# A change to a kernel

A Trainium2 kernel in Tile. Each change is traced through the code before it is run; then its result is given, and at the end why.

## The inputs

From the reference program:

~~~python
D_MODEL = 1024
BATCH = 1
SEQ = 512
DEPTH = 2
DEC_BATCH = 1
DEC_SEQ = 64
PAST_LEN = 512
CHUNK = 64
N_A_LAYERS = DEPTH // 2
N_B_LAYERS = DEPTH - N_A_LAYERS
CONV_WIDTH = 31
CONV_STATE = CONV_WIDTH - 1
N_HEADS = 16
HEAD_DIM = D_MODEL // N_HEADS
N_KV_HEADS = 4
GROUP = N_HEADS // N_KV_HEADS
D_FF = -(-8 * D_MODEL // (3 * 256)) * 256
Q_BLOCK = 128
EPS = 1e-6
kernel_name = "yoco_conformer_conv_stick_breaking_stream_step"
_drawn_inputs = setup_inputs
def setup_inputs(seed: int = 0) -> dict:
    key = jax.random.key(seed)
    ks = jax.random.split(key, 24)
    f32 = jnp.float32
    D, HD, KVD = D_MODEL, N_HEADS * HEAD_DIM, N_KV_HEADS * HEAD_DIM
    def nrm(k, shape, scale):
        return jax.random.normal(k, shape, f32) * scale
    def gain(k, shape):
        return 1.0 + 0.05 * jax.random.normal(k, shape, f32)
    return {
        "x_prompt": nrm(ks[0], (BATCH, SEQ, D), 1.0),
        "x_sample": nrm(ks[1], (DEC_BATCH, DEC_SEQ, D), 1.0),
        "state_conv": nrm(ks[2], (N_A_LAYERS, DEC_BATCH, CONV_STATE, D), 0.5),
        "cache_k": nrm(ks[3], (DEC_BATCH, PAST_LEN, N_KV_HEADS, HEAD_DIM), 1.0),
        "cache_v": nrm(ks[4], (DEC_BATCH, PAST_LEN, N_KV_HEADS, HEAD_DIM), 1.0),
        "a_norm_g": gain(ks[5], (N_A_LAYERS, D)),
        "conv_w_in": nrm(ks[6], (N_A_LAYERS, D, 2 * D), D ** -0.5),
        "conv_b_in": nrm(ks[7], (N_A_LAYERS, 2 * D), 0.02),
        "conv_w_dw": nrm(ks[8], (N_A_LAYERS, CONV_WIDTH, D), CONV_WIDTH ** -0.5),
        "conv_b_dw": nrm(ks[9], (N_A_LAYERS, D), 0.02),
        "conv_ln_g": gain(ks[10], (N_A_LAYERS, D)),
        "conv_ln_b": nrm(ks[11], (N_A_LAYERS, D), 0.02),
        "conv_w_out": nrm(ks[12], (N_A_LAYERS, D, D), D ** -0.5),
        "conv_b_out": nrm(ks[13], (N_A_LAYERS, D), 0.02),
        "kv_norm_g": gain(ks[14], (D,)),
        "w_kv": nrm(ks[15], (D, 2 * KVD), D ** -0.5),
        "b_norm_g": gain(ks[16], (N_B_LAYERS, D)),
        "w_q": nrm(ks[17], (N_B_LAYERS, D, HD), D ** -0.5),
        "w_o": nrm(ks[18], (N_B_LAYERS, HD, D), HD ** -0.5),
        "ffn_norm_g": gain(ks[19], (DEPTH, D)),
        "ffn_w_gu": nrm(ks[20], (DEPTH, D, 2 * D_FF), D ** -0.5),
        "ffn_w_down": nrm(ks[21], (DEPTH, D_FF, D), D_FF ** -0.5),
        "final_norm_g": gain(ks[22], (D,)),
    }
def setup_inputs(seed=0):
    import zlib
    import numpy as np
    out = dict(_drawn_inputs(seed))
    spreads = {}
    factors = {'conv_ln_b': 4.063, 'b_norm_g': 5.208}
    for name, (base, spread) in spreads.items():
        noise = np.random.default_rng([zlib.crc32(name.encode()), seed]).standard_normal(out[name].shape)
        drawn = base * np.exp(spread * noise) if base else spread * noise
        out[name] = __import__('jax').numpy.asarray(drawn.astype(out[name].dtype))
    for name, factor in factors.items():
        out[name] = (out[name] * factor).astype(out[name].dtype)
    return out
~~~

## The kernel

This version passes the check below. Parts that the changes do not touch are left out, as marked.

~~~python
import concourse.bass as bass
from concourse import mybir
F32 = mybir.dt.float32
F32R = mybir.dt.float32r
AF = mybir.ActivationFunctionType
ALU = mybir.AluOpType
P = 128
D = 1024
NC = D // P
SEQ = 512
DEC = 64
T = SEQ + DEC
HA = 288
W = 31
CS = W - 1
HALVES = ((0, HA), (HA, T - HA))
PAST = 512
DFF = 2816
NF = DFF // P
EPS = 1e-6
NEG = -1e30
PRIO = 300
UW = CS + SEQ + CS + DEC
YW = UW - CS
HY = 304
YO = 512 - HY
O0 = 512 - HA
KW = SEQ + 64 + PAST + DEC
V_AG, V_BIN, V_BDW, V_LNG, V_LNB, V_BOUT = 0, 8, 24, 32, 40, 48
# ... lines 30 to 37 stand in the diff
    def __init__(self, nc, pool, srcs, ahead_load=3, ahead_cast=1):
        self.nc, self.pool, self.srcs = nc, pool, srcs
        self.al, self.ac = ahead_load, ahead_cast
        self.raw, self.cast, self.nl, self.nhi, self.ncast, self.pos = {}, {}, 0, 0, 0, 0
    def _load(self):
        ap, n = self.srcs[self.nl]
        t = self.pool.tile([P, 1024], F32, name=f"wr{self.nl}", tag="wr", bufs=3)
        self.nc.sync.dma_start(t[:, :n], ap)
        self.raw[self.nl] = (t, n)
        self.nl += 1
    def _cast_hi(self):
        i = self.nhi
        while self.nl <= i:
            self._load()
        t, n = self.raw[i]
        hi = self.pool.tile([P, 1024], F32R, name=f"wh{i}", tag="wh", bufs=2)
        self.nc.scalar.activation(hi[:, :n], t[:, :n], AF.Copy)
        self.cast[i] = hi
        self.nhi += 1
    def _cast_lo(self):
        i = self.ncast
        t, n = self.raw.pop(i)
        hi = self.cast[i]
        lo = self.pool.tile([P, 1024], F32R, name=f"wl{i}", tag="wl", bufs=2)
        self.nc.vector.tensor_tensor(lo[:, :n], t[:, :n], hi.bitcast(F32)[:, :n], op=ALU.subtract)
        self.cast[i] = (hi, lo)
        self.ncast += 1
    def hi_to(self, i):
        while self.nhi <= min(i, len(self.srcs) - 1):
            self._cast_hi()
    def start(self):
        for _ in range(self.al):
            self._load()
    def cast_to(self, i):
        while self.ncast <= min(i, len(self.srcs) - 1):
            self.hi_to(self.ncast)
            self._cast_lo()
    def next(self, ahead=None):
        i = self.pos
        self.pos += 1
        self.cast_to(i + (self.ac if ahead is None else ahead))
# ... lines 79 to 84 stand in the diff
    PSUM = bass.MemoryType.PSUM
    ctx = ExitStack()
    base = ctx.enter_context(tc.tile_pool(name="base", bufs=1))
    wpool = ctx.enter_context(tc.tile_pool(name="wpool", bufs=1))
    xpool = ctx.enter_context(tc.tile_pool(name="xpool", bufs=1))
    def flat(ap):
        return ap.rearrange("p k n -> p (k n)")
    srcs = []
    for c in range(NC):
        srcs += [(w_in[NC + c], 1024), (w_in[c], 1024)]
    def gu_srcs(l, ms):
        return [(gu[l, m + o], 1024) for m in ms for o in (0, NF)]
    def down_srcs(l):
# ... lines 98 to 104 left out
    ws = Weights(nc, wpool, srcs)
    h_all = base.tile([P, NC, T], F32, name="h")
    h = [h_all[:, c, :] for c in range(NC)]
    vecs = base.tile([P, NV], F32, name="vecs")
# ... lines 109 to 113 left out
    for _ in range(2):
        ws._load()
    ones = base.tile([P, P], F32, name="ones")
    nc.gpsimd.memset(ones, 1.0)
    ident = base.tile([P, P], F32, name="ident")
    nc.gpsimd.affine_select(ident, ones, pattern=[[-1, P]], compare_op=ALU.is_equal, fill=0.0, base=0, channel_multiplier=1)
    eps = base.tile([P, 1], F32, name="eps")
# ... lines 121 to 128 left out
    def col(i):
        return vecs[:, i : i + 1]
# ... lines 131 to 140 left out
    def bcast(cs, rc, blocks, o, r):
        nb = len(blocks)
        dg = base.tile([P, 5, P], F32, name="dg", tag="sq")
        nc.vector.tensor_tensor(
            dg[:, :nb, :], ident.unsqueeze(1).to_broadcast([P, nb, P]), rc[:, :nb].unsqueeze(2).to_broadcast([P, nb, P]), op=ALU.mult
        )
        b0 = blocks[0]
        for i, tb in enumerate(blocks):
            nc.tensor.matmul(cs[:, o + tb - b0 : o + tb - b0 + P], ones, dg[:, i, :], start=True, stop=True)
        nc.scalar.activation(r, cs[:, o : o + r.shape[1]], AF.Copy)
    class Norm:
        def __init__(self, name, split=NC - 1):
            self.name, self.split = name, split
            self.parts = [base.tile([P, T], F32, name=f"ss{i}_{name}", tag=f"ssum{i}") for i in range(2)]
        def add(self, c):
            i = int(c >= self.split)
            acc = self.parts[i]
            if c in (0, self.split):
                nc.scalar.activation(acc, h[c], AF.Square)
                return
            t = base.tile([P, T], F32, name=f"sq_{self.name}{c}", tag="sq")
            nc.scalar.activation(t, h[c], AF.Square)
            eng = nc.vector if i else nc.gpsimd
            eng.tensor_tensor(acc, acc, t, op=ALU.add)
        def rstd(self, pst):
            r = base.tile([P, T], F32, name=f"r_{self.name}", tag="r")
            cs = pst.tile([P, 1024], F32, name=f"cs_{self.name}", tag="st")
            self.rc = base.tile([P, 5], F32, name=f"rc_{self.name}", tag="rc", bufs=2)
# ... lines 169 to 171 left out
    def split_h(c, g):
        hi, lo = (xpool.tile([P, T], F32R, name=f"x{p}{c}", tag=f"x{p}{c}") for p in "hl")
        last_act[0] = nc.scalar.activation(hi, h[c], AF.Copy, scale=col(g + c))
        nc.vector.scalar_tensor_tensor(lo, h[c], col(g + c), hi.bitcast(F32), op0=ALU.mult, op1=ALU.subtract)
        return hi, lo
    def by_half(x):
        return [tuple(t[:, a : a + w] for t in x) for (a, w) in HALVES]
    def mm(dst, wt, xs, first=True, last=True, ks=None):
        hi, lo = wt
# ... lines 181 to 190 left out
    def full(ps):
        return [ps[:, O0 + a : O0 + a + w] for (a, w) in HALVES]
    def ps_tile(pool, name):
        return pool.tile([P, 1024], F32, name=name, tag="mm")
    def gate_up(l, m, xs, r, pool):
        pg = ps_tile(pmm, f"pg{l}_{m}")
# ... lines 197 to 199 left out
        nc.scalar.activation(t1, t1, AF.Silu)
        pu = ps_tile(pmm, f"pu{l}_{m}")
        mm(full(pu), ws.next(), xs)
        t2 = tmp.tile([P, T], F32, name=f"t2_{l}_{m}", tag="t", bufs=3)
        nc.vector.tensor_tensor(t2, pu[:, O0 : O0 + T], r, op=ALU.mult)
        nc.vector.tensor_tensor(t2, t2, t1, op=ALU.mult)
        ah = pool.tile([P, T], F32R, name=f"ah{l}_{m}", tag=f"ah{m}")
        al = pool.tile([P, T], F32R, name=f"al{l}_{m}", tag=f"al{m}")
        nc.scalar.activation(ah, t2, AF.Copy)
        nc.vector.tensor_tensor(al, t2, ah.bitcast(F32), op=ALU.subtract)
        return (ah, al)
    def down_proj(l, acts, g_next, nrm_next):
        xt2 = []
        for m in range(NC):
            pd = ps_tile(pmm, f"pd{l}_{m}")
            for i, (a, b) in enumerate(DK):
                mm(full(pd), ws.next(), acts[a:b], first=(i == 0), last=(i == 2))
            nc.vector.tensor_tensor(h[m], pd[:, O0 : O0 + T], h[m], op=ALU.add)
            if g_next is not None:
                xt2.append(split_h(m, g_next))
            nrm_next.add(m)
# ... lines 221 to 539 stand in the diff
            nrm.add(m)
    with ExitStack() as s0:
        pmm = s0.enter_context(tc.tile_pool(name="pmm0", bufs=3, space=PSUM))
        pst = s0.enter_context(tc.tile_pool(name="pst0", bufs=1, space=PSUM))
        tmp = s0.enter_context(tc.tile_pool(name="tmp0", bufs=1))
        ap = s0.enter_context(tc.tile_pool(name="act0", bufs=1))
        r = nrm.rstd(pst)
        acts = [by_half(gate_up(0, m, xs, r, ap)) for m in range(NF)]
        nrm = Norm("kv")
        xt = down_proj(0, acts, V_KVG, nrm)
        xs = [by_half(x) for x in xt]
    s_att = ExitStack()
    att = s_att.enter_context(tc.tile_pool(name="att", bufs=1))
    kst = [att.tile([P, KW], F32R, name=f"kst{g}") for g in range(4)]
    vh, vl = [], []
    for b in range(9):
        for lst, nm in ((vh, "vh"), (vl, "vl")):
            t = att.tile([P, 384], F32R, name=f"{nm}{b}")
            nc.gpsimd.memset(t.bitcast(F32).rearrange("p (t s d) -> p t s d", t=2, s=3)[:, :, 1, :], 0.0)
            lst.append(t)
    qf = [att.tile([P, SEQ], F32, name=f"qf{j}") for j in range(NC)]
# ... lines 561 to 583 left out
    with ExitStack() as s0:
        pmm = s0.enter_context(tc.tile_pool(name="pmm2", bufs=3, space=PSUM))
        pst = s0.enter_context(tc.tile_pool(name="pst2", bufs=1, space=PSUM))
# ... lines 587 to 590 left out
        for t in range(2):
# ... lines 592 to 596 left out
            pk = ps_tile(pmm, f"pk{t}")
# ... lines 598 to 617 left out
        for i, tb in enumerate(BLK):
# ... lines 619 to 635 left out
        xs = [by_half(split_h(c, V_BG)) for c in range(NC)]
# ... lines 637 to 642 left out
    with ExitStack() as s0:
        pz = s0.enter_context(tc.tile_pool(name="pz", bufs=5, space=PSUM))
        pav = s0.enter_context(tc.tile_pool(name="pav", bufs=1, space=PSUM))
# ... lines 646 to 649 left out
        tbl = nc.scalar.preload_act_table_set("natural_log_exp_and_others")
# ... lines 651 to 725 left out
            hi = sc.tile([P, 512], F32R, name="hi", tag="hi", bufs=5)
            lo = sc.tile([P, 512], F32R, name="lo", tag="lo", bufs=5)
# ... lines 728 to 829 left out
        ops = [by_half((oh[k], ol[k])) for k in range(4, 8)]
# ... lines 831 to 835 left out
        xs = [by_half(split_h(m, V_FG + NC)) for m in range(NC)]
# ... lines 837 to 875 left out
        st=state_conv[0, 0].T.reshape(NC, P, CS),
# ... lines 877 to 907 left out
    csp = res["csp"].reshape(D, CS).T
    css = res["css"].reshape(D, CS).T
    kp = res["kp"].reshape(256, SEQ).T
    ks = res["ks"].reshape(256, DEC).T
# ... lines 912 to 917 left out
~~~

## The check

Each version is built for the chip and then run in the instruction-level simulator with its race detector on. The run must end, and the outputs must be finite and agree with the reference within bounds. A version can fail by a data race, a semaphore race, a deadlock, NaN or inf, wrong values, a read of memory that it has not written, or a refusal by the build. The simulator fills memory that was never written with NaN and refuses most reads of bytes that still belong to an earlier tile. Tile gives a tile its slot at its first write; tiles of one tag take their slots in the order in which the code first writes them, while other ready work may be reordered; a deadlock over slots is found when the kernel is built. The race detector takes semaphore waits and drains, with what follows from them, as order. Queue order serves between TensorE's matmuls and transposes, except in the row-tile case below; on another engine it does not order a compute instruction's write after an earlier compute instruction's read, whatever the distance. It also counts as data races, when nothing orders them, two engines on one PSUM bank and 32-partition quadrant, reads included; two matmuls from different row tiles of one tiling mode into one bank and quadrant; and two Pool instructions in which different Q7 cores both read or both write the same 16 partitions, the cores being counted from each operand's start partition. A wait on an engine's compute instruction covers its earlier compute instructions. Most reads of SBUF or PSUM bytes last written under another tensor's name are refused, padding included.

## Change 1, to the kernel above

~~~diff
--- before.py
+++ after.py
@@ -30,8 +30,11 @@
 V_FG, V_KVG, V_BG, V_FIN, V_DW = 56, 72, 80, 88, 96
 NV = V_DW + NC * W
 N_PE = (6, 6, 6, 6, 6, 6, 10, 16)
-N_POOL = (11, 11, 11, 11, 11, 11, 10, 7)
+N_POOL = (12, 12, 12, 12, 12, 12, 10, 7)
 N_WARM = 16
+N_PR = 5
+K_AT = 6
+Z_DVE = (0,)
 DK = ((0, 8), (8, 16), (16, 22))
 BLK = (0, 128, 256, 384, 448)
 class Weights:
@@ -79,6 +82,68 @@
         while self.nl < min(i + self.al + 1, len(self.srcs)):
             self._load()
         return self.cast.pop(i)
+class Plan:
+    LAT = {"DVE": 0.13, "Pool": 0.1}
+    def __init__(self):
+        self.ops, self.w, self.r = [], {}, {}
+    def op(self, eng, cost, fn, reads=(), writes=(), lat=0.0):
+        i, deps = len(self.ops), set()
+        for k in reads:
+            if k in self.w:
+                deps.add(self.w[k])
+            self.r.setdefault(k, []).append(i)
+        for k in writes:
+            deps.update(self.r.pop(k, ()))
+            if k in self.w:
+                deps.add(self.w[k])
+            self.w[k] = i
+        deps.discard(i)
+        self.ops.append((eng, cost, fn, deps, lat))
+    def order(self):
+        n = len(self.ops)
+        succ = [[] for _ in range(n)]
+        for i, o in enumerate(self.ops):
+            for d in o[3]:
+                succ[d].append(i)
+        def edge(d, i):
+            a, b = self.ops[d], self.ops[i]
+            return a[4] + (self.LAT.get(a[0], 0.0) if a[0] == b[0] else 0.2)
+        rank = [0.0] * n
+        for i in range(n - 1, -1, -1):
+            rank[i] = self.ops[i][1] + max((edge(i, j) + rank[j] for j in succ[i]), default=0.0)
+        left = [len(o[3]) for o in self.ops]
+        ready = {}
+        avail = [0.0] * n
+        for i, o in enumerate(self.ops):
+            if not left[i]:
+                ready.setdefault(o[0], []).append(i)
+        free, start = {}, [0.0] * n
+        for _ in range(n):
+            best = None
+            for e, lst in ready.items():
+                if not lst:
+                    continue
+                t = max(free.get(e, 0.0), min(avail[i] for i in lst))
+                if best is None or t < best[0]:
+                    best = (t, e)
+            t, e = best
+            i = max((i for i in ready[e] if avail[i] <= t), key=lambda i: (rank[i], -i))
+            ready[e].remove(i)
+            start[i] = t
+            end = t + self.ops[i][1]
+            free[e] = end
+            for j in succ[i]:
+                avail[j] = max(avail[j], end + edge(i, j))
+                left[j] -= 1
+                if not left[j]:
+                    ready.setdefault(self.ops[j][0], []).append(j)
+        self.start, self.rank = start, rank
+        self.end = max(free.values())
+        return sorted(range(n), key=lambda i: (start[i], i))
+    def emit(self):
+        for i in self.order():
+            if self.ops[i][2] is not None:
+                self.ops[i][2]()
 def build(tc, xT, vec, st, ck, cv, w_in, w_out, gu, down, wk, wv, wq, wo, yT, csp, css, kp, ks, vp, vs):
     nc = tc.nc
     from contextlib import ExitStack
@@ -221,319 +286,357 @@
         return xt2
     E = mybir.EngineType
     with ExitStack() as s0:
-        pp = s0.enter_context(tc.tile_pool(name="pp0", bufs=2, space=PSUM))
+        pp = s0.enter_context(tc.tile_pool(name="pp0", bufs=1, space=PSUM))
         cp = s0.enter_context(tc.tile_pool(name="conv", bufs=1))
+        plan = Plan()
+        op = plan.op
+        X = {}
+        def tile(key, tag, shape, dt=F32, pool=cp):
+            X[key] = pool.tile(list(shape), dt, name="_".join(map(str, key)), tag=tag)
+            return X[key]
+        def ps2(key, tag):
+            return tile(key, tag, (P, 1024), pool=pp)
+        def act(n, scaled=True):
+            return 0.186 + n * 0.000834 if scaled else 0.16 + n * 0.000715
+        def dve(n, ptr=False):
+            return n / 960 + (0.13 if ptr else 0.07)
+        def pool(n):
+            return 0.15 + n * 0.0021
         dwh = cp.tile([P, NC * W], F32R, name="dwh")
         dwl = cp.tile([P, NC * W], F32, name="dwl")
         ones_k = cp.tile([P, P], F32, name="ones_k")
         nc.gpsimd.memset(ones_k, -2.0 / D)
-        u = [None] * NC
-        ur = [None] * NC
-        y = [None] * NC
-        py = [None] * NC
-        pacc = [None] * NC
-        yd = [None] * NC
-        dg = [{} for c in range(NC)]
-        sg = [None] * NC
-        kneg = [None]
-        def new_u(c):
-            u[c] = cp.tile([P, UW], F32, name=f"u{c}", tag="u", bufs=4)
-            nc.gpsimd.memset(u[c][:, 0:CS], 0.0)
-            nc.sync.dma_start(u[c][:, CS + SEQ : CS + SEQ + CS], st[c])
-        def gate(c, pg):
-            sg[c] = cp.tile([P, T], F32, name=f"sg{c}", tag="t", bufs=3)
-            nc.vector.tensor_tensor(sg[c], pg[:, O0 : O0 + T], r, op=ALU.mult)
-            nc.scalar.activation(sg[c], sg[c], AF.Sigmoid, bias=col(V_BIN + NC + c))
-        def glu_a(c, pa):
-            ta = cp.tile([P, T], F32, name=f"ta{c}", tag="t", bufs=3)
-            nc.vector.tensor_tensor(ta, pa[:, O0 : O0 + T], r, op=ALU.mult)
-            for (us, a, b) in ((CS, 0, SEQ), (CS + SEQ + CS, SEQ, T)):
-                nc.vector.scalar_tensor_tensor(
-                    u[c][:, us : us + b - a], ta[:, a:b], col(V_BIN + c), sg[c][:, a:b], op0=ALU.add, op1=ALU.mult
-                )
-            nc.sync.dma_start(csp[c], u[c][:, SEQ : SEQ + CS])
-            nc.sync.dma_start(css[c], u[c][:, UW - CS : UW])
-            hi, lo = (cp.tile([P, UW], F32R, name=f"u{p}{c}", tag=f"u{p}") for p in "hl")
-            nc.scalar.activation(hi, u[c], AF.Copy)
-            ur[c] = (hi, lo)
-        def glu_b(c):
-            hi, lo = ur[c]
-            nc.vector.tensor_tensor(lo, u[c], hi.bitcast(F32), op=ALU.subtract)
-        def diag(c, step=0, nsteps=1):
-            for i in range(step, N_PE[c], nsteps):
-                if i in dg[c]:
-                    continue
-                dh, dl = (cp.tile([P, P], F32R, name=f"dg{p}{c}_{i}", tag=f"dg{p}{i}") for p in "hl")
-                k = c * W + 2 * i
-                nc.scalar.activation(dh, ident, AF.Copy, scale=dwh.bitcast(F32)[:, k : k + 1])
-                nc.scalar.activation(dl, ident, AF.Copy, scale=dwl[:, k : k + 1])
-                dg[c][i] = (dh, dl)
-        def conv_pe(c):
-            py[c] = pp.tile([P, 1024], F32, name=f"py{c}", tag="y")
-            uh, ul = ur[c]
-            n = N_PE[c]
-            for i in range(n):
-                dh, dl = dg[c][i]
-                for j, (a, b) in enumerate(((dh, uh), (dh, ul), (dl, uh))):
-                    for (o, w) in ((0, HY), (HY, YW - HY)):
-                        nc.tensor.matmul(
-                            py[c][:, YO + o : YO + o + w], a, b[:, 2 * i + o : 2 * i + o + w],
-                            start=(i == 0 and j == 0), stop=(i == n - 1 and j == 2),
-                        )
+        r = base.tile([P, T], F32, name="r_a", tag="r")
+        wpos = [0]
+        def load(i):
+            def f():
+                assert ws.nl == i
+                ws._load()
+            op("SP", 1.5, f, writes=[("wr", i % 3)], lat=2.0)
+        def cast(i):
+            op("ACT", 0.95, ws._cast_hi, reads=[("wr", i % 3)], writes=[("wh", i % 2)])
+            op("DVE", 1.135, ws._cast_lo, reads=[("wr", i % 3), ("wh", i % 2)], writes=[("wl", i % 2)])
+        def take(ahead=1):
+            i = wpos[0]
+            wpos[0] += 1
+            load(i + 3)
+            if ahead:
+                cast(i + 1)
+            return i
+        def mm_op(dst, ps, i, xkey, k, n=NC):
+            def f():
+                mm(full(X[dst]), ws.cast[i], [X[xkey + (k,)]] * n, ks=(k,))
+            op("PE", 0.745, f, reads=[("wh", i % 2), ("wl", i % 2), xkey + (k, "h"), xkey + (k, "l")], writes=[ps])
+        def newps(key, tag):
+            op("PE", 0.0, lambda: ps2(key, tag), writes=[tag])
+        def table(name):
+            op("ACT", 1.3, lambda: nc.scalar.preload_act_table_set(name), writes=["tbl"])
+        table("sqrt_and_others")
+        for i in range(3):
+            op("IN", (4.0, 8.5, 1.0)[i], None, writes=[("wr", i % 3), "in"])
+        for c in range(0, NC, 2):
+            op("IN2", 1.6 if c else 6.1, None, writes=[("h", c), ("h", c + 1), "in2"])
+        op("PE", 0.0, lambda: ps2(("warm",), "y0"), writes=["y0"])
+        for i in range(N_WARM):
+            op("PE", 0.21, lambda: nc.tensor.matmul(X[("warm",)][:, 0:P], ones, ones, start=True, stop=True), writes=["y0"])
+        cast(0)
+        def split_x(c):
+            def hi():
+                a, b = (xpool.tile([P, T], F32R, name=f"x{p}{c}", tag=f"x{p}{c}") for p in "hl")
+                X[("xt", c)] = (a, b)
+                X[("x", c)] = by_half((a, b))
+                nc.scalar.activation(a, h[c], AF.Copy, scale=col(V_AG + c))
+            def lo():
+                a, b = X[("xt", c)]
+                nc.vector.scalar_tensor_tensor(b, h[c], col(V_AG + c), a.bitcast(F32), op0=ALU.mult, op1=ALU.subtract)
+            op("ACT", act(T), hi, reads=[("h", c)], writes=[("x", c, "h")])
+            op("DVE", dve(T, True), lo, reads=[("h", c), ("x", c, "h")], writes=[("x", c, "l")])
+        for c in range(NC):
+            split_x(c)
+        for c in range(NC):
+            key = ("sqx", c)
+            def f(c=c, key=key):
+                t = tile(key, f"y{c}", (P, YW))[:, :T]
+                if c in (3, 6, 7):
+                    nc.scalar.activation(t, h[c], AF.Square)
+                else:
+                    (nc.gpsimd if c % 2 == 0 else nc.vector).tensor_tensor(t, h[c], h[c], op=ALU.mult)
+            eng = "ACT" if c in (3, 6, 7) else ("Pool" if c % 2 == 0 else "DVE")
+            op(eng, {"ACT": act(T, False), "Pool": pool(T), "DVE": dve(T)}[eng], f, reads=[("h", c)], writes=[("y", c)])
+            if c > 1 and eng != "ACT":
+                def g(c=c, eng=eng):
+                    a, b = X[("sqx", c % 2)], X[("sqx", c)]
+                    (nc.gpsimd if eng == "Pool" else nc.vector).tensor_tensor(a[:, :T], a[:, :T], b[:, :T], op=ALU.add)
+                op(eng, pool(T) if eng == "Pool" else dve(T), g, reads=[("y", c)], writes=[("y", c % 2)])
+        wi = take()
+        newps(("pg", 0), "mm0")
+        for k in range(NC):
+            mm_op(("pg", 0), "mm0", wi, ("x",), k)
+        newps(("cs",), "y1")
+        for j, c in enumerate((3, 1, 0, 6, 7)):
+            def f(c=c, j=j):
+                for i, tb in enumerate(BLK):
+                    nc.tensor.matmul(
+                        X[("cs",)][:, i : i + 1], X[("sqx", c)][:, tb : tb + P], ones[:, 0:1],
+                        start=(i == 0 and j == 0), stop=(j == 4), skip_group_check=True,
+                    )
+            op("PE", 0.55, f, reads=[("y", c)], writes=["y1"])
+        rc = base.tile([P, 5], F32, name="rc_a", tag="rc", bufs=2)
+        op("ACT", 0.15, lambda: nc.scalar.activation(rc, X[("cs",)][:, 0:5], AF.Sqrt, bias=eps, scale=1.0 / D), reads=["y1", "tbl"], writes=["rc"])
+        op("DVE", 0.1, lambda: nc.vector.reciprocal(rc, rc), writes=["rc"])
+        def diag5(key, tag, v):
+            t = tile(key, tag, (P, YW + 34))[:, : 5 * P].rearrange("p (b n) -> p b n", b=5)
+            nc.vector.tensor_tensor(
+                t, ident.unsqueeze(1).to_broadcast([P, 5, P]), v.unsqueeze(2).to_broadcast([P, 5, P]), op=ALU.mult
+            )
+            X[key] = t
+        op("DVE", 0.75, lambda: diag5(("dga",), "yd", rc), reads=["rc"], writes=["yd"])
+        def f():
+            for i, tb in enumerate(BLK):
+                nc.tensor.matmul(X[("cs",)][:, 256 + tb : 256 + tb + P], ones, X[("dga",)][:, i, :], start=True, stop=True)
+        op("PE", 1.2, f, reads=["yd"], writes=["y1"])
+        op("ACT", act(T, False), lambda: nc.scalar.activation(r, X[("cs",)][:, 256 : 256 + T], AF.Copy), reads=["y1"], writes=["r"])
+        table("sigmoid_and_others")
+        op("ACT", 0.3, lambda: nc.scalar.activation(dwh, vecs[:, V_DW:NV], AF.Copy), writes=["dwh"], reads=["tbl"])
+        op("DVE", 0.33, lambda: nc.vector.tensor_tensor(dwl, vecs[:, V_DW:NV], dwh.bitcast(F32), op=ALU.subtract), reads=["dwh"], writes=["dwl"])
         def taps(c):
             ts = [t for t in range(W) if t % 2 or t // 2 >= N_PE[c]]
             return ts[: len(ts) - N_POOL[c]], ts[len(ts) - N_POOL[c] :]
-        def conv_dve(c, own=False):
+        def gate(c):
+            def f():
+                t = tile(("sg", c), f"t{c % 3}", (P, T))
+                nc.vector.tensor_tensor(t, X[("pg", c)][:, O0 : O0 + T], r, op=ALU.mult)
+            def g():
+                t = X[("sg", c)]
+                nc.scalar.activation(t, t, AF.Sigmoid, bias=col(V_BIN + NC + c))
+            op("DVE", dve(T), f, reads=["mm0", "r"], writes=[f"t{c % 3}"])
+            op("ACT", act(T), g, reads=["tbl"], writes=[f"t{c % 3}"])
+        def glu(c):
+            ut = f"u{c % 4}"
+            def init():
+                t = tile(("u", c), ut, (P, UW))
+                nc.gpsimd.memset(t[:, 0:CS], 0.0)
+            def past():
+                nc.sync.dma_start(X[("u", c)][:, CS + SEQ : CS + SEQ + CS], st[c])
+            def f():
+                t = tile(("ta", c), "ta", (P, T))
+                nc.vector.tensor_tensor(t, X[("pa", c)][:, O0 : O0 + T], r, op=ALU.mult)
+            def g():
+                for (us, a, b) in ((CS, 0, SEQ), (CS + SEQ + CS, SEQ, T)):
+                    nc.vector.scalar_tensor_tensor(
+                        X[("u", c)][:, us : us + b - a], X[("ta", c)][:, a:b], col(V_BIN + c), X[("sg", c)][:, a:b],
+                        op0=ALU.add, op1=ALU.mult,
+                    )
+            def out():
+                nc.sync.dma_start(csp[c], X[("u", c)][:, SEQ : SEQ + CS])
+                nc.sync.dma_start(css[c], X[("u", c)][:, UW - CS : UW])
+            op("Pool", 0.06, init, writes=[ut])
+            op("SP", 0.5, past, writes=[ut], lat=2.0)
+            op("DVE", dve(T), f, reads=["mm1", "r"], writes=["ta"])
+            op("DVE", 0.86, g, reads=["ta", f"t{c % 3}"], writes=[ut])
+            op("SP", 1.0, out, reads=[ut])
+        def conv(c):
+            dts, pts = taps(c)
+            ut, yt, pt = f"u{c % 4}", f"y{c % 2}", f"pacc{c % 3}"
+            base_w = V_DW + c * W
+            own = c == NC - 1
+            def hi():
+                a = tile(("uh", c), "uh", (P, UW), F32R)
+                nc.scalar.activation(a, X[("u", c)], AF.Copy)
+            def lo():
+                b = tile(("ul", c), "ul", (P, UW), F32R)
+                nc.vector.tensor_tensor(b, X[("u", c)], X[("uh", c)].bitcast(F32), op=ALU.subtract)
+            op("ACT", act(UW, False), hi, reads=[ut], writes=["uh"])
+            op("DVE", dve(UW), lo, reads=[ut, "uh"], writes=["ul"])
+            for i in range(N_PE[c]):
+                def f(i=i):
+                    dh, dl = (tile((f"dg{p}", c, i), f"dg{p}{i}", (P, P), F32R) for p in "hl")
+                    k = c * W + 2 * i
+                    nc.scalar.activation(dh, ident, AF.Copy, scale=dwh.bitcast(F32)[:, k : k + 1])
+                    nc.scalar.activation(dl, ident, AF.Copy, scale=dwl[:, k : k + 1])
+                op("ACT", 0.59, f, reads=["dwh", "dwl"], writes=[("dg", i)])
+            newps(("py", c), yt)
+            n = N_PE[c]
+            for i in range(n):
+                def f(i=i):
+                    dh, dl = X[("dgh", c, i)], X[("dgl", c, i)]
+                    uh, ul = X[("uh", c)], X[("ul", c)]
+                    for j, (a, b) in enumerate(((dh, uh), (dh, ul), (dl, uh))):
+                        for (o, w) in ((0, HY), (HY, YW - HY)):
+                            nc.tensor.matmul(
+                                X[("py", c)][:, YO + o : YO + o + w], a, b[:, 2 * i + o : 2 * i + o + w],
+                                start=(i == 0 and j == 0), stop=(i == n - 1 and j == 2),
+                            )
+                op("PE", 0.77, f, reads=[("dg", i), "uh", "ul"], writes=[yt])
+            for i, t in enumerate(dts):
+                def f(i=i, t=t):
+                    src, wt = X[("u", c)][:, t : t + YW], col(base_w + t)
+                    if own:
+                        if i == 0:
+                            nc.vector.tensor_scalar(tile(("yd",), "yd", (P, YW + 34))[:, :YW], src, wt, None, op0=ALU.mult)
+                            return
+                        dst = X[("yd",)][:, :YW]
+                    else:
+                        dst = X[("py", c)][:, YO : YO + YW]
+                    nc.vector.scalar_tensor_tensor(dst, src, wt, dst, op0=ALU.mult, op1=ALU.add)
+                op("DVE", dve(YW, True), f, reads=[ut], writes=["yd" if own else yt])
+            for i, t in enumerate(pts):
+                m = (c * 16 + i) % N_PR
+                def f(i=i, t=t, m=m):
+                    src, wt = X[("u", c)][:, t : t + YW], col(base_w + t)
+                    if i == 0:
+                        nc.scalar.activation(tile(("pacc", c), pt, (P, YW)), src, AF.Identity, scale=wt, bias=col(V_BDW + c))
+                    else:
+                        nc.scalar.activation(tile(("pr", c, i), f"pr{m}", (P, YW)), src, AF.Copy, scale=wt)
+                def g(i=i):
+                    a = X[("pacc", c)]
+                    nc.gpsimd.tensor_tensor(a, a, X[("pr", c, i)], op=ALU.add)
+                op("ACT", act(YW) + (0.09 if i == 0 else 0), f, reads=[ut], writes=[f"pr{m}" if i else pt])
+                if i:
+                    op("Pool", pool(YW), g, reads=[f"pr{m}"], writes=[pt])
+            if c >= K_AT - 1:
+                def f():
+                    a = X[("pacc", c)]
+                    nc.gpsimd.tensor_tensor(a, a, X[("kneg",)], op=ALU.add)
+                op("Pool", pool(YW), f, reads=["kneg"], writes=[pt])
+            def f():
+                nc.vector.tensor_tensor(tile(("y", c), f"y{c}", (P, YW)), X[("py", c)][:, YO : YO + YW], X[("pacc", c)], op=ALU.add)
+            op("DVE", dve(YW), f, reads=[yt, pt], writes=[("y", c)])
             if own:
-                yd[c] = cp.tile([P, YW], F32, name=f"yd{c}", tag="yd")
-                dst = yd[c]
-            else:
-                dst = py[c][:, YO : YO + YW]
-            for i, t in enumerate(taps(c)[0]):
-                wt = col(V_DW + c * W + t)
-                if own and i == 0:
-                    nc.vector.tensor_scalar(dst, u[c][:, t : t + YW], wt, None, op0=ALU.mult)
-                else:
-                    nc.vector.scalar_tensor_tensor(dst, u[c][:, t : t + YW], wt, dst, op0=ALU.mult, op1=ALU.add)
-                yield
-        def conv_pool(c):
-            acc = pacc[c] = cp.tile([P, YW], F32, name=f"pacc{c}", tag="pacc", bufs=3)
-            for i, t in enumerate(taps(c)[1]):
-                wt = col(V_DW + c * W + t)
-                if i == 0:
-                    nc.scalar.activation(acc, u[c][:, t : t + YW], AF.Identity, scale=wt, bias=col(V_BDW + c))
-                else:
-                    pr = cp.tile([P, YW], F32, name=f"pr{c}_{i}", tag="pr", bufs=6)
-                    nc.scalar.activation(pr, u[c][:, t : t + YW], AF.Copy, scale=wt)
-                    nc.gpsimd.tensor_tensor(acc, acc, pr, op=ALU.add)
-                yield
-            if c > 4:
-                nc.gpsimd.tensor_tensor(acc, acc, kneg[0], op=ALU.add)
-        def combine(c):
-            y[c] = cp.tile([P, YW], F32, name=f"y{c}", tag=f"y{c}")
-            nc.vector.tensor_tensor(y[c], py[c][:, YO : YO + YW], pacc[c], op=ALU.add)
-            if yd[c] is not None:
-                nc.vector.tensor_tensor(y[c], y[c], yd[c], op=ALU.add)
-        def run(gen, n=None):
-            for _ in gen if n is None else zip(range(n), gen):
-                pass
-        sq = [None] * NC
+                op("DVE", dve(YW), lambda: nc.vector.tensor_tensor(X[("y", c)], X[("y", c)], X[("yd",)][:, :YW], op=ALU.add), reads=["yd"], writes=[("y", c)])
+        def add(eng, dst, dk, src, sk):
+            e = nc.vector if eng == "DVE" else nc.gpsimd
+            op(eng, dve(YW) if eng == "DVE" else pool(YW), lambda: e.tensor_tensor(X[dst][:, :YW], X[dst][:, :YW], X[src], op=ALU.add), reads=[sk], writes=[dk])
         def square(c):
-            sq[c] = cp.tile([P, YW], F32, name=f"ysq{c}", **(dict(tag="sq", bufs=2) if c else dict(tag="sq0")))
-            nc.scalar.activation(sq[c], y[c], AF.Square)
-        class Chains:
-            def __init__(self):
-                self.q, self.last = [], None
-            def step(self, n=1):
-                for _ in range(n):
-                    while self.q:
-                        g = self.q[1] if len(self.q) > 1 and self.last is self.q[0] else self.q[0]
-                        self.last = g
-                        try:
-                            next(g)
-                            break
-                        except StopIteration:
-                            self.q.remove(g)
-            def finish(self, g):
-                while g in self.q:
-                    self.step()
-        with tc.manual_schedule(engines={E.PE, E.DVE, E.Activation, E.Pool}):
-            nc.scalar.preload_act_table_set("sqrt_and_others")
-            ws.cast_to(0)
-            xs = []
-            wu = pp.tile([P, 1024], F32, name="warm", tag="y")
-            for i in range(N_WARM):
-                nc.tensor.matmul(wu[:, 0:P], ones, ones, start=True, stop=True)
-            sqx = [cp.tile([P, YW], F32, name=f"sqx{c}", tag=f"y{c}")[:, :T] for c in range(NC)]
-            for c in range(NC):
-                xs.append(by_half(split_h(c, V_AG)))
-                if c in (3, 6, 7):
-                    nc.scalar.activation(sqx[c], h[c], AF.Square)
-                else:
-                    eng = nc.gpsimd if c % 2 == 0 else nc.vector
-                    eng.tensor_tensor(sqx[c], h[c], h[c], op=ALU.mult)
-                    if c > 1:
-                        eng.tensor_tensor(sqx[c % 2], sqx[c % 2], sqx[c], op=ALU.add)
-            for c in range(3):
-                new_u(c)
-            r = base.tile([P, T], F32, name="r_a", tag="r")
-            rc = base.tile([P, 5], F32, name="rc_a", tag="rc", bufs=2)
-            pg = ps_tile(pp, "pig0")
-            cs = pp.tile([P, 1024], F32, name="cs_a", tag="y")
-            pa = ps_tile(pp, "pia0")
-            wt = ws.next(0)
-            mm(full(pg), wt, xs)
-            parts = [sqx[c] for c in (3, 1, 0, 6, 7)]
-            for j, p in enumerate(parts):
-                for i, tb in enumerate(BLK):
-                    nc.tensor.matmul(
-                        cs[:, i : i + 1], p[:, tb : tb + P], ones[:, 0:1],
-                        start=(i == 0 and j == 0), stop=(j == len(parts) - 1), skip_group_check=True,
-                    )
-            wt = ws.next(0)
-            nc.scalar.activation(rc, cs[:, 0:5], AF.Sqrt, bias=eps, scale=1.0 / D)
-            nc.vector.reciprocal(rc, rc)
-            mm(full(pa), wt, xs, ks=range(4))
-            nc.scalar.preload_act_table_set("sigmoid_and_others")
-            nc.scalar.activation(dwh, vecs[:, V_DW:NV], AF.Copy)
-            nc.vector.tensor_tensor(dwl, vecs[:, V_DW:NV], dwh.bitcast(F32), op=ALU.subtract)
-            bcast(cs, rc, BLK, 256, r)
-            mm(full(pa), wt, xs, ks=range(4, NC))
-            gate(0, pg)
-            ws.cast_to(2)
-            diag(0)
-            ws.hi_to(3)
-            dc, pc = Chains(), Chains()
-            ysum = []
-            ahead = [(6, i) for i in range(N_PE[5], N_PE[6])] + [(7, i) for i in range(N_PE[6], N_PE[7])]
-            D_, P_ = [None] * NC, [None] * NC
-            for c in range(1, NC + 1):
-                if c < NC:
-                    pg = ps_tile(pp, f"pig{c}")
-                    mm(full(pg), ws.next(0), xs)
-                P_[c - 1] = conv_pool(c - 1)
-                pc.step(1)
-                glu_a(c - 1, pa)
-                pc.step(1)
-                dc.step(1)
-                glu_b(c - 1)
-                pc.q.append(P_[c - 1])
-                dc.step(2)
-                pc.step(2)
-                if c < NC:
-                    ws.cast_to(2 * c + 1)
-                    ws.hi_to(2 * c + 2)
-                dc.step(1)
-                pc.step(1)
-                if c + 2 < NC:
-                    new_u(c + 2)
-                if c < NC:
-                    conv_pe(c - 1)
-                    gate(c, pg)
-                    dc.step(1)
-                    pc.step(1)
-                    ws.cast_to(2 * c + 2)
-                    dc.step(3)
-                    pc.step(2)
-                    if c == 7:
-                        nc.vector.scalar_tensor_tensor(ysum[0], kneg[0], 4.0, ysum[0], op0=ALU.mult, op1=ALU.add)
-                        for j in range(5):
-                            nc.vector.tensor_tensor(y[j], y[j], kneg[0], op=ALU.add)
-                            square(j)
-                            if j:
-                                nc.vector.tensor_tensor(sq[0], sq[0], sq[j], op=ALU.add)
-                        nc.vector.tensor_tensor(ysum[0], ysum[0], y[4], op=ALU.add)
-                    if c == 6:
-                        pk = ps_tile(pp, "pk")
-                        for (o, w) in ((0, HY), (HY, YW - HY)):
-                            nc.tensor.matmul(pk[:, YO + o : YO + o + w], ones_k, ysum[0][:, o : o + w], start=True, stop=True)
-                        kneg[0] = cp.tile([P, YW], F32, name="kneg")
-                        nc.scalar.activation(kneg[0], pk[:, YO : YO + YW], AF.Copy)
-                    pa = ps_tile(pp, f"pia{c}")
-                    mm(full(pa), ws.next(0), xs)
-                    if c > 1:
-                        dc.finish(D_[c - 2])
-                        pc.finish(P_[c - 2])
-                        combine(c - 2)
-                        if c == 3:
-                            ysum.append(cp.tile([P, YW], F32, name="e0", tag="e0"))
-                            nc.gpsimd.tensor_tensor(ysum[0], y[0], y[1], op=ALU.add)
-                        if c in (4, 5):
-                            nc.vector.tensor_tensor(ysum[0], ysum[0], y[c - 2], op=ALU.add)
-                    D_[c - 1] = conv_dve(c - 1)
-                    dc.q.append(D_[c - 1])
-                    for i in range(6):
-                        dc.step(1)
-                        diag(c, i, 6)
-                        if i % 2:
-                            pc.step(1)
-                            if c > 1 and ahead:
-                                diag(*ahead.pop(0), NC * W)
-                    ws.hi_to(2 * c + 3)
-            cs = ps_tile(pp, "cs_ln")
-            yblk = (0, P, 2 * P, 3 * P, YW - P)
-            def stats(t, s, first=False, last=False):
-                for j, x in enumerate((t, s)):
+            tag = f"sq{0 if c == 0 else 1 + c % 2}"
+            op("ACT", act(YW, False), lambda: nc.scalar.activation(tile(("sq", c), tag, (P, YW)), X[("y", c)], AF.Square), reads=[("y", c)], writes=[tag])
+            return tag
+        def norm_sums(c):
+            if c == 1:
+                op("DVE", dve(YW), lambda: nc.vector.tensor_tensor(tile(("ys",), "ys", (P, YW + 34))[:, :YW], X[("y", 0)], X[("y", 1)], op=ALU.add), reads=[("y", 0), ("y", 1)], writes=["ys"])
+            if c in (2, 3):
+                add("DVE", ("ys",), "ys", ("y", c), ("y", c))
+            if c < K_AT - 1:
+                return
+            for j in range(c + 1) if c == K_AT - 1 else (c,):
+                if j < K_AT - 1:
+                    add("DVE", ("y", j), ("y", j), ("kneg",), "kneg")
+                sk = square(j)
+                if 0 < j < 6:
+                    add("DVE", ("sq", 0), "sq0", ("sq", j), sk)
+                if 3 < j < 6:
+                    add("DVE", ("ys",), "ys", ("y", j), ("y", j))
+        for c in range(NC):
+            if c:
+                wi = take()
+                newps(("pg", c), "mm0")
+                for k in range(NC):
+                    mm_op(("pg", c), "mm0", wi, ("x",), k)
+            gate(c)
+            wi = take()
+            newps(("pa", c), "mm1")
+            for k in range(NC):
+                mm_op(("pa", c), "mm1", wi, ("x",), k)
+            glu(c)
+            if c == K_AT:
+                newps(("pk",), "mm0")
+                def f():
+                    for (o, w) in ((0, HY), (HY, YW - HY)):
+                        nc.tensor.matmul(X[("pk",)][:, YO + o : YO + o + w], ones_k, X[("ys",)][:, o : o + w], start=True, stop=True)
+                op("PE", 1.05, f, reads=["ys"], writes=["mm0"])
+                op("ACT", act(YW, False), lambda: nc.scalar.activation(tile(("kneg",), "kneg", (P, YW)), X[("pk",)][:, YO : YO + YW], AF.Copy), reads=["mm0"], writes=["kneg"])
+                op("DVE", dve(YW, True), lambda: nc.vector.scalar_tensor_tensor(X[("ys",)][:, :YW], X[("kneg",)], 4.0, X[("ys",)][:, :YW], op0=ALU.mult, op1=ALU.add), reads=["kneg"], writes=["ys"])
+            for d in (c - 1, c) if c == NC - 1 else (c - 1,):
+                if d >= 0:
+                    conv(d)
+                    norm_sums(d)
+        newps(("cl",), "mm0")
+        yblk = (0, P, 2 * P, 3 * P, YW - P)
+        for j, (tk, sk, a, b) in enumerate(
+            ((("ys",), ("sq", 0), "ys", "sq0"), (("y", 6), ("sq", 6), ("y", 6), "sq1"), (("y", 7), ("sq", 7), ("y", 7), "sq2"))
+        ):
+            for q, (k, dep) in enumerate(((tk, a), (sk, b))):
+                def f(j=j, q=q, k=k):
                     for i, tb in enumerate(yblk):
                         nc.tensor.matmul(
-                            cs[:, 5 * j + i : 5 * j + i + 1], x[:, tb : tb + P], ones[:, 0:1],
-                            start=(first and i == 0 and j == 0), stop=last, skip_group_check=True,
+                            X[("cl",)][:, 5 * q + i : 5 * q + i + 1], X[k][:, tb : tb + P], ones[:, 0:1],
+                            start=(j == 0 and q == 0 and i == 0), stop=(j == 2), skip_group_check=True,
                         )
-            square(5)
-            nc.vector.tensor_tensor(sq[0], sq[0], sq[5], op=ALU.add)
-            nc.vector.tensor_tensor(ysum[0], ysum[0], y[5], op=ALU.add)
-            conv_pe(NC - 1)
-            stats(ysum[0], sq[0], first=True)
-            dc.q.append(conv_dve(NC - 1, True))
-            dc.finish(D_[NC - 2])
-            pc.finish(P_[NC - 2])
-            combine(NC - 2)
-            square(NC - 2)
-            stats(y[NC - 2], sq[NC - 2])
-            dc.finish(dc.q[0])
-            pc.finish(P_[NC - 1])
-            c = NC
-            combine(c - 1)
-            square(c - 1)
-            stats(y[c - 1], sq[c - 1], last=True)
-            nc.scalar.preload_act_table_set("sqrt_and_others")
-            m1 = base.tile([P, 5], F32, name="m1")
-            m2 = base.tile([P, 5], F32, name="m2")
-            rc = base.tile([P, 5], F32, name="rc_ln", tag="rc", bufs=2)
-            nc.vector.tensor_scalar(m1, cs[:, 0:5], 1.0 / D, None, op0=ALU.mult)
-            nc.vector.tensor_tensor(m2, m1, m1, op=ALU.mult)
-            nc.vector.scalar_tensor_tensor(m2, cs[:, 5:10], 1.0 / D, m2, op0=ALU.mult, op1=ALU.subtract)
-            nc.vector.tensor_scalar(m2, m2, 0.0, None, op0=ALU.max)
-            nc.scalar.activation(rc, m2, AF.Sqrt, bias=eps)
-            nc.vector.reciprocal(rc, rc)
-            nc.vector.scalar_tensor_tensor(m1, m1, -1.0, rc, op0=ALU.mult, op1=ALU.mult)
-            nc.scalar.preload_act_table_set("silu_and_others")
-            bc = []
-            for (t, v, nm) in ((cs, rc, "a"), (pp.tile([P, 1024], F32, name="cs_b", tag="y"), m1, "b")):
-                dgr = cp.tile([P, 5, P], F32, name=f"dgr_{nm}", tag="yd" if nm == "a" else "uh")
-                nc.vector.tensor_tensor(
-                    dgr, ident.unsqueeze(1).to_broadcast([P, 5, P]), v.unsqueeze(2).to_broadcast([P, 5, P]), op=ALU.mult
-                )
+                op("PE", 0.55, f, reads=[dep], writes=["mm0"])
+        m1 = base.tile([P, 5], F32, name="m1")
+        m2 = base.tile([P, 5], F32, name="m2")
+        rc2 = base.tile([P, 5], F32, name="rc_ln", tag="rc", bufs=2)
+        newps(("cl2",), "y0")
+        def spread(ps, pk, key, tag, v, vk):
+            op("DVE", 0.75, lambda: diag5(key, tag, v), reads=[vk], writes=[tag])
+            def f():
+                t, d = X[ps], X[key]
                 for i in range(4):
-                    nc.tensor.matmul(t[:, 256 + i * P : 256 + i * P + P], ones, dgr[:, i, :], start=True, stop=True)
-                nc.tensor.matmul(t[:, 768 : 768 + DEC], ones, dgr[:, 4, P - DEC :], start=True, stop=True)
-                bc.append(t[:, 256 : 256 + T])
-            zs = []
-            pos = [ps_tile(pp, f"po{m}") for m in range(1)] + [pp.tile([P, 1024], F32, name=f"po{m}", tag="y") for m in range(1, 2)]
-            wts = [ws.next(0) for m in range(2)]
-            nmr = cp.tile([P, T], F32, name="nmr", tag="yd")
-            nc.scalar.activation(nmr, bc[1], AF.Copy)
-            z = [None] * NC
-            def z_part(c):
-                zh, zl = zs[c]
-                nc.vector.tensor_tensor(zl, z[c], zh.bitcast(F32), op=ALU.subtract)
-                for m in range(2):
-                    mm(full(pos[m]), wts[m], [by_half(zs[c])] * NC, ks=(c,))
-            for c in range(NC):
-                z[c] = cp.tile([P, YW], F32, name=f"z{c}", tag="pr", bufs=6)[:, :T]
-                nc.vector.tensor_tensor(z[c][:, 0:SEQ], y[c][:, 0:SEQ], bc[0][:, 0:SEQ], op=ALU.mult)
-                nc.vector.tensor_tensor(z[c][:, SEQ:T], y[c][:, YW - DEC : YW], bc[0][:, SEQ:T], op=ALU.mult)
-                if c == 0:
-                    nc.vector.tensor_tensor(z[c], z[c], bc[1], op=ALU.add)
+                    nc.tensor.matmul(t[:, 256 + i * P : 256 + i * P + P], ones, d[:, i, :], start=True, stop=True)
+                nc.tensor.matmul(t[:, 768 : 768 + DEC], ones, d[:, 4, P - DEC :], start=True, stop=True)
+                X[ps + ("b",)] = t[:, 256 : 256 + T]
+            op("PE", 1.5, f, reads=[tag], writes=[pk])
+        table("sqrt_and_others")
+        op("DVE", 0.1, lambda: nc.vector.tensor_scalar(m1, X[("cl",)][:, 0:5], 1.0 / D, None, op0=ALU.mult), reads=["mm0"], writes=["m1"])
+        op("DVE", 0.1, lambda: nc.vector.tensor_tensor(m2, m1, m1, op=ALU.mult), reads=["m1"], writes=["m2"])
+        op("DVE", 0.1, lambda: nc.vector.scalar_tensor_tensor(m2, X[("cl",)][:, 5:10], 1.0 / D, m2, op0=ALU.mult, op1=ALU.subtract), reads=["mm0"], writes=["m2"])
+        op("DVE", 0.1, lambda: nc.vector.tensor_scalar(m2, m2, 0.0, None, op0=ALU.max), writes=["m2"])
+        op("ACT", 0.2, lambda: nc.scalar.activation(rc2, m2, AF.Sqrt, bias=eps), reads=["m2", "tbl"], writes=["rc2"])
+        op("DVE", 0.1, lambda: nc.vector.reciprocal(rc2, rc2), writes=["rc2"])
+        spread(("cl2",), "y0", ("dgm",), "yd", m1, "m1")
+        spread(("cl",), "mm0", ("dgr",), "ys", rc2, "rc2")
+        table("silu_and_others")
+        op("ACT", act(T, False), lambda: nc.scalar.activation(tile(("rsr",), "ta", (P, T)), X[("cl", "b")], AF.Copy), reads=["mm0"], writes=["ta"])
+        wis = [take(), take(0)]
+        pts = ["mm1", "y1"]
+        for m in range(2):
+            newps(("po", m), pts[m])
+        for c in range(NC):
+            zt = f"pr{c % N_PR}"
+            def f(c=c, zt=zt):
+                z = tile(("z", c), zt, (P, YW))
+                mu = X[("cl2", "b")]
+                nc.vector.tensor_tensor(z[:, 0:SEQ], X[("y", c)][:, 0:SEQ], mu[:, 0:SEQ], op=ALU.subtract)
+                nc.vector.tensor_tensor(z[:, SEQ:T], X[("y", c)][:, YW - DEC : YW], mu[:, SEQ:T], op=ALU.subtract)
+            def g(c=c):
+                z = X[("z", c)][:, :T]
+                if c in Z_DVE:
+                    nc.vector.tensor_tensor(z, z, X[("cl", "b")], op=ALU.mult)
                 else:
-                    nc.gpsimd.tensor_tensor(z[c], z[c], nmr, op=ALU.add)
-                nc.scalar.activation(z[c], z[c], AF.Silu, scale=col(V_LNG + c), bias=col(V_LNB + c))
-                zh = cp.tile([P, YW], F32R, name=f"zh{c}", tag=f"y{c}")[:, :T]
-                zl = cp.tile([P, T], F32R, name=f"zl{c}")
-                nc.scalar.activation(zh, z[c], AF.Copy)
-                zs.append((zh, zl))
-                if c > 1:
-                    z_part(c - 2)
-            z_part(NC - 2)
-            z_part(NC - 1)
-            zs = [by_half(z) for z in zs]
+                    nc.gpsimd.tensor_tensor(z, z, X[("rsr",)], op=ALU.mult)
+            def s(c=c):
+                z = X[("z", c)][:, :T]
+                nc.scalar.activation(z, z, AF.Silu, scale=col(V_LNG + c), bias=col(V_LNB + c))
+            def hi(c=c):
+                a = tile(("zh", c), f"y{c}", (P, YW), F32R)[:, :T]
+                b = tile(("zl", c), f"zl{c}", (P, T), F32R)
+                X[("zp", c)] = by_half((a, b))
+                X[("zhl", c)] = (a, b)
+                nc.scalar.activation(a, X[("z", c)][:, :T], AF.Copy)
+            def lo(c=c):
+                a, b = X[("zhl", c)]
+                nc.vector.tensor_tensor(b, X[("z", c)][:, :T], a.bitcast(F32), op=ALU.subtract)
+            op("DVE", 0.74, f, reads=["y0", ("y", c)], writes=[zt])
+            if c in Z_DVE:
+                op("DVE", dve(T), g, reads=["mm0"], writes=[zt])
+            else:
+                op("Pool", pool(T), g, reads=["ta"], writes=[zt])
+            op("ACT", act(T) + 0.09, s, reads=["tbl"], writes=[zt])
+            op("ACT", act(T, False), hi, reads=[zt], writes=[("y", c), ("zp", c, "h")])
+            op("DVE", dve(T), lo, reads=[zt, ("zp", c, "h")], writes=[("zp", c, "l")])
+            for m in range(2):
+                mm_op(("po", m), pts[m], wis[m], ("zp",), c)
+        with tc.manual_schedule(engines={E.PE, E.DVE, E.Activation, E.Pool, E.SP}):
+            plan.emit()
+        ws.pos = wpos[0]
+        zs = [X[("zp", c)] for c in range(NC)]
         nrm = Norm("f0")
         xs = []
         for m in range(NC):
             if m < 2:
-                po = pos[m]
+                po = X[("po", m)]
             else:
-                po = ps_tile(pp, f"po{m}")
+                po = ps2(("po", m), ("mm1", "y1", "mm0", "y0")[m % 4])
                 mm(full(po), ws.next(), zs)
             nc.vector.scalar_tensor_tensor(h[m], po[:, O0 : O0 + T], col(V_BOUT + m), h[m], op0=ALU.add, op1=ALU.add)
             xs.append(by_half(split_h(m, V_FG)))
~~~

### Trace

1. Hunks in order.
   - Constants: `N_POOL` goes from 11 to 12 for c=0..5, and `N_PR`, `K_AT`, `Z_DVE` are new.
   - `class Plan`: a list scheduler at build time, whose `emit` calls closures that create tiles and instructions.
   - First block: `pp` goes to bufs=1 with tags mm0, mm1, y0, y1. `cp` gets tags u0-3, t0-2, ta, pacc0-2, pr0-4, sq0-2, ys. All work inside the `manual_schedule` region becomes `op` records.
   - LayerNorm tail: `m1` now holds the mean, and z becomes (y - mean) * rstd.
   - `manual_schedule` gains `E.SP`, `ws.pos` is set by hand, and the later `po` tiles use tags mm1, y1, mm0, y0.

2. Does the emission order respect dependences? `op` gives a reader the last writer, and gives a writer all readers popped from `self.r` plus the last writer. Every dependence has a smaller index. `order` puts an op into `ready` only at `left[j] == 0`, with `avail` at least the predecessor's end. The zero-cost `newps` can tie in start with its successor, and `(start[i], i)` breaks the tie by index. The emitted list is thus a topological order, so waits between queues follow one linear order. What remains is whether the keys cover the memory.

3. Are closures late-bound to a wrong value? The `sqx` closures carry `c=c, key=key` and `c=c, eng=eng`. In `conv`, the taps carry `i=i, t=t, m=m`, and c, `pt`, `yt` are locals of the call. The z closures carry `c=c`. `r` and `rc` are read at emission, where they still name `r_a` and `rc_a`, because the later statistic is called `rc2`. `def pool(n)` shadows nothing inside `tile`, which takes `pool` as a parameter.

4. Weights. `take` with i=0 plans `load(3)` and `cast(1)`. `load(3)` writes ("wr",0), whose readers are the two halves of cast(0). Middle, i=8: `load(11)` uses slot 2 after cast(8), planned at i=7; cast(9) writes wh1 after the matmuls of weight 7. Last: i=16 gives load(19) and cast(17); i=17 gives load(20) and no cast. That leaves nl=21 and nhi=ncast=18. `ws.pos = 18`, so the next `next()` casts 18 and 19, both loaded, then loads 21 into the slot of the popped 18. The counts agree.

5. `_cast_hi` takes `self.nhi`, not the planned i. Could cast(3) be emitted before cast(2)? cast(2) waits for the matmuls of pg0, cast(3) for those of pa0. The model has wr0 arriving at 4.0 and wr1 at 12.5, so pg0 starts well ahead. Later pg(c+1) waits on the short read in `gate(c)`, while pa(c+1) waits on the read in `glu(c)`, and the gate path also carries the Sigmoid. Nothing forces the order of two casts explicitly, and a swap would stop the build at `ws.cast[i]` or the assert. The priorities point to ascending order, but this is not proved by hand for every trip. It stays the residual risk.

6. PSUM. Four tags of [P,1024] fp32 take two banks each, eight in all, as two tags with two buffers did.
   - mm0: pg0, pg1, ..., pg6, pk, pg7, cl. Each `newps` writes mm0 after the gate or kneg read.
   - y0: warm, py0, 2, 4, 6, cl2. y1: cs, py1, 3, 5, 7, po1. The combine reads `yt` before each change away from a py tile.
   - mm1: pa0..pa7, then po0.

   Each matmul writes its key, so k=0 comes first and the accumulation flags keep their sense. In cl the only start is j=0, q=0, i=0, first in a serial chain. `spread(("cl",), ...)` sets start again in that bank only after both reads of the sums.

7. Two engines on one bank: ACT copies `X[("cl","b")]` to rsr while DVE multiplies z0 by it, with no edge in the plan. The detector counts reads against reads. Both are accesses to one tensor, and Tile serializes any same-bank pair of two engines within a tensor, so the plan's silence does not leave them unordered.

8. SBUF tag reuse.
   - u0: u_0 then u_4. `init` for 4 writes u0 after out, hi, lo and all taps of conv(0), planned in trip 1.
   - pr: c=0 i=1 gives m=1, i=5 gives m=0; c=7 i=6 gives m=3. Each ACT write follows the Pool read of the former tile. z5 takes pr0 after z0's hi and lo reads.
   - y{c}: the sqx tiles 2, 4, 5 are folded and 0, 1, 3, 6, 7 read by PE before the combine writes ("y",c). zh writes after z's read of y, under the same key.
   - yd: dga, conv 7 sum, dgm. ys: sums, dgr. ta: ta_c, rsr. Every reader names its key.

9. Space, padded to 32 bytes: one pr tile fewer is -2432, ta is +2304, and e0 (2432) becoming ys (2560) is +128. The sum is 0. uh held a 2560-byte dgr before and pads to 2560 now. The room is unchanged.

10. Values. Taps for c=0: 31 - 6 = 25 = 13 DVE + 12 Pool. c=6: 21 = 11 + 10. c=7: 15 = 8 + 7. kneg comes from ys = y0+y1+y2+y3, complete in trip 4, and pk runs in trip 6. ys then gets 4·kneg, and y4 and y5 after their shifts. y0..4 are shifted once, and y5, 6, 7 through pacc (`c >= K_AT - 1`). sq0 gathers 0..5; sq6 is in sq1 and sq7 in sq2, as the stats read them. All channels carry the same shift, so mean and variance agree. (y - m1)·rstd equals the old form.

11. Legality and written bytes: Pool touches only SBUF operands (among them pacc, pr, kneg, rsr, z). Each DVE op has one PSUM input at most. u is covered by 0:30 memset, 30:542, 542:572 DMA and 572:636. z and zh are read only on `:T`, which is written. diag5 fills exactly 5·128 = 640 = YW + 34.

12. Tables: Sqrt, Sigmoid and Silu ops read "tbl", and each `table` writes it after those readers. Copy, Square and Identity are cheap filler functions, which by the Trainium skill's page on ScalarE activation LUTs appear in every set.

13. Weighing. No key is missing for any reused slot, the space sum is zero and the algebra holds. The riskiest new access is the PE read of `ws.cast[i]` out of a counter-driven cast. It is closed by `writes=[("wh", i % 2)]` together with the priorities, the second part only by estimate. The forecast is that the version passes; should it fail, the build would stop on a swapped cast.

Verdict before the run: it passes the check (chance of passing: 79 in 100).

### Result

The version passed the check.

## Why change 1 passed

A near version deadlocked:

~~~text
DeadlockException: Deadlock detected!
Tile wh18_2290 (needed by I-2291, InstActivation from kernel.py::57) is waiting for a slot of tag 'wh' of pool 'wpool' (bufs=2); all of that tag's slots are held by wh16_2032, wh17_2164.
Tile wr21_2523 (needed by I-2524, InstDMACopy from kernel.py::48) is waiting for a slot of tag 'wr' of pool 'wpool' (bufs=3); all of that tag's slots are held by wr18_1880, wr19_2288, wr20_2308.
If the tiles on a line above must be live at the same time, raise bufs= for their tag or give some of them another tag.
  line 1006, in kernel: with tile.TileContext(nc) as tc:
~~~

From that version to this one:

~~~diff
--- before.py
+++ after.py
@@ -317,9 +317,10 @@
             op("ACT", 0.95, ws._cast_hi, reads=[("wr", i % 3)], writes=[("wh", i % 2)])
             op("DVE", 1.135, ws._cast_lo, reads=[("wr", i % 3), ("wh", i % 2)], writes=[("wl", i % 2)])
-        def take():
+        def take(ahead=1):
             i = wpos[0]
             wpos[0] += 1
             load(i + 3)
-            cast(i + 1)
+            if ahead:
+                cast(i + 1)
             return i
         def mm_op(dst, ps, i, xkey, k, n=NC):
@@ -587,5 +588,5 @@
         table("silu_and_others")
         op("ACT", act(T, False), lambda: nc.scalar.activation(tile(("rsr",), "ta", (P, T)), X[("cl", "b")], AF.Copy), reads=["mm0"], writes=["ta"])
-        wis = [take(), take()]
+        wis = [take(), take(0)]
         pts = ["mm1", "y1"]
         for m in range(2):
@@ -626,5 +627,5 @@
             for m in range(2):
                 mm_op(("po", m), pts[m], wis[m], ("zp",), c)
-        with tc.manual_schedule(engines={E.PE, E.DVE, E.Activation, E.Pool}):
+        with tc.manual_schedule(engines={E.PE, E.DVE, E.Activation, E.Pool, E.SP}):
             plan.emit()
         ws.pos = wpos[0]
~~~

The code most easily breaks where `wis = [take(), take(0)]` plans both weight handovers before any `mm_op(("po", m), ...)`. `Plan.op` orders a write only after the last recorded writer and the readers already recorded.

The first call, i=16, plans `load(19)` and `cast(17)`. That cast reuses slot 1, whose pa7 matmuls with weight 15 are already recorded. The second, i=17, plans only `load(20)`. With the near version's plain `take()` it also planned `cast(18)`, writing `("wh", 0)` when no matmul of weight 16 was in the plan. Those matmuls, recorded later, then took `cast(18)` as the last writer of their key, so the conversion had to be emitted before the matmuls that still need `wh16`.

The message shows this: `wh18_2290` waits while `wh16_2032` and `wh17_2164` hold both slots. `wr21_2523` waits behind `wr18_1880`, `wr19_2288` and `wr20_2308`; likely a consequence, because `wr18` is released only after cast 18.

Here `if ahead:` drops that cast. The repair also adds `E.SP` to the manual schedule; the run does not separate its effect, but the missing order on `wh` is removed by `if ahead:` alone. After `plan.emit()` all po0 and po1 matmuls stand in the code. `ws.pos` is 18, and the next `ws.next()` casts 18 and 19 into slots whose last readers come earlier.

The deciding rule is Tile's slot order, in part given in the check and shown by the message, together with the engine order that `manual_schedule` fixes: a slot passes on only after its old tile's accesses, tiles of one tag follow code order, and on a listed engine a write that waits for a slot holds up everything written after it. The near version yielded no program for a chip. The passing version on a chip: not run.

The trace in hindsight. The forecast was right. Step 4 decided it: it recounted "i=17 gives load(20) and no cast" and the resume at 18 correctly. It did not say why a cast there would be fatal: both takes precede the po matmuls, so no matmul that reads `wh16` would yet be recorded when that write is planned. Step 13 placed the main risk in swapped casts instead. Two sentences of the trace say too much. Step 5 says that a swap would stop the build, but two swapped casts with no matmul or load between them would only run the counter in order. Step 12 credits the skill page with Square in every set, while that page names relu, copy, identity and abs. The pass settles step 5's doubt: no swapped cast stopped this build. That doubt rested on estimated priorities, a guess rather than a proof. Step 4's three initial loads, of which two are printed, and step 6's accumulation flags, set in the body of `mm`, rest partly on left-out lines.

To carry over. When a planner derives order from readers recorded so far, check that a prefetch reusing a slot is planned after every use of the slot's old tile, especially where two handovers are taken before either one's matmuls.
